# A change to a kernel

A Trainium2 kernel in raw Bass. Each change is traced through the code before it is run; then its result is given, and at the end why.

## The inputs

From the reference program:

~~~python
D_MODEL = 2048
BATCH = 1
SEQ = 256
DEPTH = 1
MIX_WIDTH = D_MODEL
DA_WIDTH = MIX_WIDTH // 2
RW_WIDTH = MIX_WIDTH - DA_WIDTH
DA_HEADS = 8
DA_V_DIM = DA_WIDTH // DA_HEADS
DA_QK_DIM = DA_V_DIM // 2
RW_HEAD_SIZE = 64
RW_HEADS = RW_WIDTH // RW_HEAD_SIZE
RW_DECAY_LORA = 64
RW_A_LORA = 64
RW_GATE_LORA = 160
IN_COLS = 3 * DA_WIDTH + 3 * RW_WIDTH
Q_BLOCK = 128
N_GROUPS = 4
EXPERTS_PER_GROUP = 8
N_EXPERTS = N_GROUPS * EXPERTS_PER_GROUP
TOP_K_IN_GROUP = 2
D_EXPERT = 512
MOE_BLOCK = 128
NORM_EPS = 1e-6
LN_X_EPS = 64e-5
kernel_name = 'hybrid_diffattn_rwkv7_hmoe'
_drawn_inputs = setup_inputs
def setup_inputs(seed: int = 0) -> dict:
    key = jax.random.key(seed)
    keys = iter(jax.random.split(key, 48))
    def nrm(shape, scale):
        return scale * jax.random.normal(next(keys), shape, jnp.float32)
    def uni(shape, lo, hi):
        return jax.random.uniform(next(keys), shape, jnp.float32, lo, hi)
    L, D = DEPTH, D_MODEL
    return {
        'x': nrm((BATCH, SEQ, D), 1.0),
        'g_mix': 1.0 + nrm((L, D), 0.02),
        'w_in': nrm((L, D, IN_COLS), D ** -0.5),
        'w_out': nrm((L, MIX_WIDTH, D), MIX_WIDTH ** -0.5),
        'da_lambda_q1': nrm((L, DA_QK_DIM), 0.1),
        'da_lambda_k1': nrm((L, DA_QK_DIM), 0.1),
        'da_lambda_q2': nrm((L, DA_QK_DIM), 0.1),
        'da_lambda_k2': nrm((L, DA_QK_DIM), 0.1),
        'da_subln_g': 1.0 + nrm((L, DA_V_DIM), 0.02),
        'rw_mu_x': uni((L, 3, D), 0.0, 1.0),
        'rw_mu_rkv': uni((L, 3, RW_WIDTH), 0.0, 1.0),
        'rw_w0': uni((L, RW_WIDTH), -2.5, 0.5),
        'rw_w1': nrm((L, D, RW_DECAY_LORA), D ** -0.5),
        'rw_w2': nrm((L, RW_DECAY_LORA, RW_WIDTH), 0.3 * RW_DECAY_LORA ** -0.5),
        'rw_a0': nrm((L, RW_WIDTH), 0.1),
        'rw_a1': nrm((L, D, RW_A_LORA), D ** -0.5),
        'rw_a2': nrm((L, RW_A_LORA, RW_WIDTH), 0.5 * RW_A_LORA ** -0.5),
        'rw_g1': nrm((L, D, RW_GATE_LORA), D ** -0.5),
        'rw_g2': nrm((L, RW_GATE_LORA, RW_WIDTH), RW_GATE_LORA ** -0.5),
        'rw_k_k': 0.85 + nrm((L, RW_WIDTH), 0.02),
        'rw_k_a': 1.0 + nrm((L, RW_WIDTH), 0.02),
        'rw_r_k': nrm((L, RW_HEADS, RW_HEAD_SIZE), 0.1),
        'rw_ln_w': 1.0 + nrm((L, RW_WIDTH), 0.02),
        'rw_ln_b': nrm((L, RW_WIDTH), 0.01),
        'g_ffn': 1.0 + nrm((L, D), 0.02),
        'moe_w_group': nrm((L, D, N_GROUPS), D ** -0.5),
        'moe_b_group': nrm((L, N_GROUPS), 0.01),
        'moe_w_expert': nrm((L, D, N_EXPERTS), D ** -0.5),
        'moe_b_expert': nrm((L, N_GROUPS, EXPERTS_PER_GROUP), 0.01),
        'moe_w_gate': nrm((L, N_EXPERTS, D, D_EXPERT), D ** -0.5),
        'moe_w_up': nrm((L, N_EXPERTS, D, D_EXPERT), D ** -0.5),
        'moe_w_down': nrm((L, N_EXPERTS, D_EXPERT, D), D_EXPERT ** -0.5),
        'g_final': 1.0 + nrm((D,), 0.02),
    }
def setup_inputs(seed=0):
    import zlib
    import numpy as np
    out = dict(_drawn_inputs(seed))
    spreads = {}
    factors = {'rw_k_k': 29.907,
     'rw_k_a': 3.26,
     'rw_ln_w': 4.867,
     'rw_ln_b': 17.551,
     'moe_b_group': 24.093,
     'moe_b_expert': 15.145,
     'g_final': 7.539,
     'da_lambda_k1': 4.476,
     'da_lambda_q2': 4.53,
     'da_subln_g': 8.0,
     'g_ffn': 3.457}
    for name, (base, spread) in spreads.items():
        noise = np.random.default_rng([zlib.crc32(name.encode()), seed]).standard_normal(out[name].shape)
        drawn = base * np.exp(spread * noise) if base else spread * noise
        out[name] = __import__('jax').numpy.asarray(drawn.astype(out[name].dtype))
    for name, factor in factors.items():
        out[name] = (out[name] * factor).astype(out[name].dtype)
    return out
~~~

## The kernel

This version passes the check below. Parts that the changes do not touch are left out, as marked.

~~~python
import math
from contextlib import ExitStack
import concourse.bass as bass
from concourse import mybir
ALU = mybir.AluOpType
ACT = mybir.ActivationFunctionType
AX = mybir.AxisListType
F32 = mybir.dt.float32
I32 = mybir.dt.int32
P = 128
S = 256
D = 2048
TT = S // P
L = 64
NC = S // L
KT = D // P
CW = 512
MW = D // 2
MT = MW // P
# ... lines 20 to 32 left out
        self.eng, self.sem, self.start, self.base, self.n = eng, sem, 0, 0, 0
    def mark(self, ins):
        ins.then_inc(self.sem, 1)
        self.n += 1
    def join(self):
        self.eng.wait_ge(self.sem, self.base + self.n)
# ... lines 39 to 44 left out
def one(p):
    return slice(p, p + 1) if isinstance(p, int) else bass.ds(p, 1)
def bcast(ap, n):
    return ap.unsqueeze(2).broadcast_to([ap.shape[0], ap.shape[1], n])
def hybrid_layer(nc, x, g_mix, w_in, w_out, da_lambda_q1, da_lambda_k1, da_lambda_q2, da_lambda_k2, da_subln_g,
# ... lines 50 to 52 left out
    with ExitStack() as ctx:
        def sb(name, shape, dt=F32):
            return ctx.enter_context(nc.sbuf_tensor(name, shape, dt))
        def sem(name):
            return ctx.enter_context(nc.semaphore(name))
        ps = ctx.enter_context(nc.psum_tensor("ps", [P, 8, CW], F32))
# ... lines 59 to 61 left out
        oT = sb("oT", [P, KT, S])[:, :, :]
        wk = sb("wk", [P, 5376])
        ident = sb("ident", [P, P])
        same16 = sb("same16", [P, P])
        same32 = sb("same32", [P, P])
        same64 = sb("same64", [P, P])
        cross64 = sb("cross64", [P, P])
        causal = sb("causal", [P, 2, P])
# ... lines 70 to 76 stand in the diff
            n = 1
            for k in shape:
# ... lines 79 to 83 left out
        def work(off, *shape):
            n = 1
            for k in shape:
                n *= k
            v = wk[:, off:off + n]
            if len(shape) == 2:
                v = v.rearrange("p (a b) -> p a b", a=shape[0])
            if len(shape) == 3:
                v = v.rearrange("p (a b c) -> p a b c", a=shape[0], b=shape[1])
            return v, off + n
        eslot = [ring[:, s * ESLOT:(s + 1) * ESLOT] for s in range(ESLOTS)]
        o = ESLOTS * ESLOT
        projR, o = area(o, 3 * MT, S)
        attn_area = o
        projA, o = area(o, 3 * MT, S)
        lw, o = area(o, MT, S)
        asig, o = area(o, MT, S)
        gate, o = area(o, MT, S)
        otok, o = area(o, TT * MT, P)
        mixB, _ = area(o, KT, S)
        kk, o = area(o, MT, S)
        tmp, o = area(o, MT, S)
# ... lines 106 to 121 left out
        before = otok.rearrange("p a b -> p (a b)")[:, MW:MW + 4 * S].rearrange("p (a b) -> p a b", a=4)
        V_GMIX, V_MUX, V_MU, V_W0, V_A0 = 0, 16, 64, 88, 96
        V_KK, V_KA, V_RK, V_LNW, V_LNB, V_SUB = 104, 112, 120, 128, 136, 144
        NA_ROWS, NB_ROWS = 104, 41
        def col(c, n=1):
            return vec[:, c:c + n]
        def pcol(t, c, p):
            return t[:, one(p + c)]
        amats, ARs, Kts, Bts, rkrs, tokss, TuFs = ([None, None] for _ in range(7))
        q = 0
        for par in range(2):
            amats[par], q = work(q, NC, 4, L)
        ARin, q = work(q, NC, 2, L)
        for par in range(2):
# ... lines 136 to 139 left out
        vst, q = work(q, S)
        assert q <= 5376
        spare = otok.rearrange("p a b -> p (a b)")
        for par in range(2):
# ... lines 144 to 151 left out
        tmpf = tmp.rearrange("p a b -> p (a b)")
        Rs, SA, Hs = tmpf[:, 0:L], tmpf[:, L:2 * L], [tmpf[:, 2 * L:3 * L], tmpf[:, 3 * L:4 * L]]
# ... lines 154 to 177 stand in the diff
        eps6 = small[:, 6:7]
        epsln = small[:, 7:8]
# ... lines 180 to 183 left out
        omka = small[:, 16:24]
# ... lines 185 to 190 stand in the diff
        s_rows = sem("vector_rows_landed")
# ... lines 192 to 213 left out
        s_nst = sem("kk_norms_rooted")
        r_g = sem("pair_decay_summed")
        r_e = sem("pair_decay_exps")
        r_h = sem("pair_state_scales")
        r_prep = sem("pair_factors_ready")
        r_vst = sem("pair_v_staged")
        r_arc = sem("pair_factors_copied")
# ... lines 221 to 223 left out
        r_bn = sem("pair_bonus_ready")
# ... lines 225 to 234 left out
        r_tk = sem("pair_turned")
# ... lines 236 to 239 left out
        r_y = sem("pair_outputs_done")
        r_yv = sem("pair_outputs_copied_first_head")
        r_yw = sem("pair_outputs_copied_second_head")
        s_pa = sem("qkv_block_projected")
        s_paA = sem("qkv_block_copied")
        s_mean = sem("group_mean_done")
# ... lines 246 to 258 stand in the diff
        t_mx = sem("head_max_ready")
        t_p = sem("head_exps_ready")
        t_a = sem("head_weights_ready")
        t_at = sem("head_weights_turned")
        t_ata = sem("head_weights_turned_copied")
        t_o = sem("head_output_done")
        t_ov = sem("head_output_copied")
        t_osq = sem("head_output_squared")
        s_uo = sem("out_block_done")
        s_uov = sem("out_block_added")
# ... lines 269 to 407 left out
        RB = 3 * MW // CW
# ... lines 409 to 414 stand in the diff
            for v, n in group:
                if len(v.shape) == 3:
                    v = v.rearrange("a b c -> a (b c)")
                eng.dma_start(dst[at:at + n, :], v.rearrange("a (k p) -> (a k) p", p=P)).then_inc(s_rows, 16)
# ... lines 419 to 421 left out
        def _(sp):
            def load_rkv(n, first=False):
                for kq in range(4):
                    if not first:
                        sp.wait_ge(s_free, n * 4 + (kq - 3))
                    sp.dma_start(eslot[kq].rearrange("p (k n) -> p k n", k=KQ),
                                 w_in_t[:, kq * KQ:(kq + 1) * KQ, bass.ds(n * CW + RW0, CW)]).then_inc(s_ring[kq], 16)
# ... lines 429 to 453 left out
            sp.wait_ge(r_yv, MT + 1)
            sp.wait_ge(r_yw, MT + 1)
# ... lines 456 to 459 left out
            sp.dma_start(br[:, 0:NG], moe_b_group.broadcast_to([P, NG])).then_inc(m_lr, 16)
            sp.dma_start(br[:, NG:NG + NE], moe_b_expert.rearrange("a g n -> a (g n)").broadcast_to([P, NE])).then_inc(m_lr, 16)
# ... lines 462 to 464 left out
            sp.dma_start(gvec, g_ffn.broadcast_to([P, D])).then_inc(m_gv, 16)
            def load_chunk(s, e, j, done):
# ... lines 467 to 473 stand in the diff
                               m_ring[(n + LEAD) % MSLOTS])
# ... lines 475 to 481 left out
            with sp.Fori(0, 7) as i:
                for q in range(MSLOTS, MSLOTS + 4 * CHUNKS):
                    sp.wait_ge(m_read, i * (4 * CHUNKS) + (q - MSLOTS + 1))
                    if q % CHUNKS == 4:
                        sp.sem_inc(m_turn, 1)
# ... lines 487 to 494 left out
            with sp.If(units > 0):
                with sp.Fori(0, UNITS) as u:
                    with sp.If(units > u):
                        e = sp.value_load(unit_i[0:1, bass.ds(u, 1)], min_val=0, max_val=NE - 1)
                        sp.wait_ge(m_read, u * CHUNKS + NE * CHUNKS)
                        sp.sem_inc(m_turn, 1)
                        for j in range(CHUNKS):
                            load_chunk(j, bass.ds(e, 1), j, m_more)
                    sp.sem_inc(m_turn, 1)
# ... lines 504 to 509 left out
        def _(pool):
# ... lines 511 to 517 stand in the diff
            g.memset(epsln, 64e-5).then_inc(s_mask, 1)
            own.join()
            own.mark(g.affine_select(out=ident[:, :], in_=ident[:, :], compare_op=ALU.not_equal, fill=1.0,
# ... lines 521 to 533 left out
            lo, hi = slice(0, L), slice(L, P)
            own.mark(g.tensor_tensor(mask2[:, :, :], causal[:, :, lo], same64[:, lo].unsqueeze(1).broadcast_to([P, 2, L]), ALU.mult))
# ... lines 536 to 542 stand in the diff
            own.mark(g.tensor_tensor(cross64[:, lo], cross64[:, lo], cross64[:, hi], ALU.add))
# ... lines 544 to 546 left out
            own.mark(g.tensor_tensor(same32[:, lo], same32[:, lo], same32[:, hi], ALU.add))
# ... lines 548 to 590 stand in the diff
            for h in range(MT):
                own.mark(g.memset(slopes[:, h:h + 1], 8.0 * 2.0 ** (-(h + 1))))
# ... lines 593 to 595 left out
            own.mark(g.affine_select(out=dist[:, 0:P], in_=dist[:, 0:P], compare_op=ALU.is_ge, fill=NEG, base=0,
                                     pattern=[[-1, P]], channel_multiplier=1))
# ... lines 598 to 606 stand in the diff
            g.tensor_copy(iota4, iotai).then_inc(m_io, 1)
# ... lines 608 to 611 left out
        def _(pe):
# ... lines 613 to 751 left out
            def solve(p, par, k):
# ... lines 753 to 777 left out
                else:
# ... lines 779 to 794 left out
                    if c == NC - 1:
                        last.then_inc(r_y, 1)
            def project(p, par, step):
                for i in (2 * step, 2 * step + 1):
                    c, kq, half = i // 8, i // 2 % 4, i % 2
                    if c == 0 and half == 0:
# ... lines 801 to 808 stand in the diff
                                  start=(kq == 0 and k == 0), stop=(kq == 3 and k == KQ - 1))
# ... lines 810 to 814 left out
            pe.sem_inc(r_y, 1)
            for i in range(16):
                c, kq = i // 4, i % 4
                if i == 4:
                    pe.wait_ge(s_prA, 4 * RB)
# ... lines 820 to 826 left out
                if c == 0:
                    pe.wait_ge(s_ring[kq], (RB - 1) * 16 + 16)
                if kq == 0:
                    if c < 2:
                        pe.wait_ge(s_nst, c + 3)
                    else:
                        pe.wait_ge(s_prA, 4 * RB + c - 1)
# ... lines 834 to 839 left out
                elif kq == 3:
# ... lines 841 to 846 stand in the diff
                    solve(p, par, k)
                    if more:
                        if k == 0:
                            products(q, qar)
                        elif k == 1:
                            bonus(q, qar)
                        elif k < 10:
                            inverse(q, k - 2)
                        elif k == 10:
                            turn_vb(q, qar)
# ... lines 857 to 886 stand in the diff
                    if t == 0:
                        pe.wait_ge(s_ring[s], uses)
                    wv = eslot[s].rearrange("p (k n) -> p k n", k=4)
                    for k in range(4):
                        last = mm(ps[:, 4 + t, :], oT[:, half * MT + 4 * u + k, t * P:(t + 1) * P], wv[:, k, :],
                                  start=(u == 0 and k == 0), stop=(u == 1 and k == 3))
                    if t == 1:
# ... lines 894 to 924 stand in the diff
                    last = pe.transpose(ps[:, m // 2, (m % 2) * S + t * P:(m % 2) * S + (t + 1) * P],
                                        otok[:, t * MT + m, :], ident[:, :])
# ... lines 927 to 1073 left out
        def _(act):
# ... lines 1075 to 1142 left out
            def power(q, n):
                act.wait_ge(r_sq, q * 4 + n + 1)
                width = (L, 2 * L, 2 * L)[n]
                a.copy(Wm[second, :, :], ps[second, 2, 0:NC * width].rearrange("p (c t) -> p c t", c=NC)[:, :, 0:L]).then_inc(r_sqa, 1)
# ... lines 1147 to 1184 left out
            def solve_copy(p, par, k):
                c, phase = k // 3, k % 3
                act.wait_ge(r_s, p * 11 + k + 1)
                at = ps[second, 5, phase * L:(phase + 1) * L]
                if phase < 2:
                    a.copy((Rs, SA)[phase][second, :], at).then_inc(r_sw, 1)
                else:
                    a.activation(Hs[(c + 1) % 2][second, :], at, ACT.Copy, scale=hscs[par][second, c:c + 1]).then_inc(r_sw, 1)
            def qkv_copy(p, par, c):
                if c < 2:
                    act.wait_ge(s_pa, p * 2 + c + 1)
# ... lines 1196 to 1201 stand in the diff
                    if k < 11:
                        solve_copy(p, par, k)
                    if more and 2 <= k < 5:
# ... lines 1205 to 1210 stand in the diff
                        merge(q, k // 2 - 3)
                    if more and k == 10:
                        token_vb(q, qar)
                    if prep and k == 10:
                        act.wait_ge(r_sv, p * 11 + 9)
                        state_scales(par)
                if more:
                    token_k(q, qar)
                act.wait_ge(r_y, p + 2)
                a.copy(oT[second, one(p + MT), :], ps[second, 3, 0:S]).then_inc(r_yw, 1)
# ... lines 1221 to 1253 stand in the diff
                act.wait_ge(s_ot, b + 1)
                a.activation(oT[:, 2 * b:2 * b + 2, :].rearrange("p a b -> p (a b)"), ps[:, b, :], ACT.Copy,
                             scale=subg).then_inc(s_oT, 1)
            act.sem_inc(m_add, 4)
            act.sem_inc(m_ss, 1)
            act.sem_inc(m_ya, 1)
            act.sem_inc(m_yv, 1)
            for n in range(2 * D // CW):
                j, t = n // 2, n % 2
                act.wait_ge(s_uov, MT + 2 + n + 1)
                act.wait_ge(m_ss, n + 1)
                a.activation(scratch, res[:, t, j * CW:(j + 1) * CW], ACT.Square,
                             accum_out=ssb[:, t, j:j + 1]).then_inc(m_ss, 1)
# ... lines 1267 to 1339 left out
        def _(dve):
# ... lines 1341 to 1377 left out
            def mix_block(n):
                dve.wait_ge(s_prA, 4 * n + 8)
                src = projR[:, 4 * n:4 * n + 4, :]
                own.join()
                own.mark(v.tensor_tensor(before[:, :, 1:S], src[:, :, 0:S - 1], src[:, :, 1:S], ALU.subtract))
                own.mark(v.tensor_scalar(before[:, :, 0:1], src[:, :, 0:1], -1.0, None, ALU.mult))
                own.join()
                for m in range(4):
                    own.mark(v.scalar_tensor_tensor(src[:, m, :], before[:, m, :], col(V_MU + 4 * n + m), src[:, m, :],
                                                    ALU.mult, ALU.add))
# ... lines 1388 to 1393 left out
            for b in range(4):
                two = slice(2 * b, 2 * b + 2)
# ... lines 1396 to 1418 stand in the diff
                own.mark(v.tensor_tensor_scan(Gs[:, :], again[:, :], lwf[:, at], 0.0, ALU.mult, ALU.add))
                own.join()
                own.mark(v.tensor_copy(gm, chunks(Gs[:, :])[:, :, 31]))
                own.join()
                own.mark(v.tensor_tensor(chunks(Gs[:, :]), chunks(Gs[:, :]), bcast(gm, L), ALU.subtract))
                own.join()
                own.mark(v.tensor_tensor(Gp[:, :], Gs[:, :], lwf[:, at], ALU.subtract))
                if not first:
                    dve.wait_ge(r_h, n)
                own.mark(v.tensor_tensor(hsa, chunks(Gs[:, :])[:, 0:NC - 1, L - 1], gm[:, 1:NC], ALU.add))
                own.join()
                dve.sem_inc(r_g, 1)
# ... lines 1431 to 1480 left out
            def power(q, n):
                dve.wait_ge(r_sq, q * 4 + n + 1)
                own.mark(v.tensor_copy(Wm[first, :, :], (left if n else plain)(ps[first, 0, :])))
                if n:
                    own.mark(add_half(0, right))
                dve.wait_ge(r_sqa, q * 3 + n + 1)
                own.join()
                v.transpose(Um, Wm).then_inc(r_xt, 1)
                if n:
                    add_half(1, right).then_inc(r_upv, 1)
            def inverse_step(q, n):
                if n == 2:
                    dve.wait_ge(r_sq, q * 4 + 4)
                else:
                    dve.wait_ge(r_up, q * 2 + 1)
                own.mark(add_half(0, plain))
                own.mark(add_half(1, plain))
                own.join()
                dve.sem_inc(r_upv, 1)
                v.transpose(Tu, Tm).then_inc(r_tu, 1)
            def whole_inverse(q, par):
                dve.wait_ge(r_up, q * 2 + 2)
                dve.wait_ge(r_tu, q * 2 + 2)
                for h, rows in enumerate((first, second)):
# ... lines 1505 to 1534 stand in the diff
                at = ps[first, 4, phase * L:(phase + 1) * L]
                if phase < 2:
                    v.tensor_copy((Rs, SA)[phase][first, :], at).then_inc(r_sv, 1)
                else:
                    if c == 0:
                        dve.wait_ge(r_h, p + 1)
                    v.tensor_scalar(Hs[(c + 1) % 2][first, :], at, hscs[par][first, c:c + 1], None, ALU.mult).then_inc(r_sv, 1)
            def pair(p, par, more=True, prep=True):
                q, qar = p + 1, 1 - par
                for k in range(12):
# ... lines 1545 to 1558 left out
                    if prep:
                        if k == 4:
                            decay_sums(p + 2)
                        elif k == 6:
# ... lines 1563 to 1593 stand in the diff
                if t == 0:
                    dve.wait_ge(s_uo, j + 1)
                else:
# ... lines 1597 to 1612 stand in the diff
                r2 = rsm.rearrange("p (t c) -> p t c", c=2)[:, :, 1]
                own.mark(v.tensor_scalar(r2, r2, nlam, None, ALU.mult))
                own.join()
                for t, cs in enumerate((slice(0, P), slice(P, 3 * P))):
                    own.mark(v.tensor_scalar(pw[:, 1, cs], pw[:, 1, cs], rsm[:, 2 * t + 1:2 * t + 2], None, ALU.mult))
                own.join()
                v.scalar_tensor_tensor(aw[:, 0:P], pw[:, 0, 0:P], rsm[:, 0:1], pw[:, 1, 0:P], ALU.mult,
# ... lines 1620 to 1637 stand in the diff
                                ALU.mult).then_inc(s_oT, 1)
# ... lines 1639 to 1645 left out
            for n in range(2 * D // CW):
# ... lines 1647 to 1651 left out
                at = res[:, t, j * CW:(j + 1) * CW]
# ... lines 1653 to 1822 left out
    for i, (shape, dtype) in enumerate(_OUTS):
# ... lines 1824 to 1829 left out
~~~

## The check

Each version is built for the chip and then run in the instruction-level simulator with its race detector on. The run must end, and the outputs must be finite and agree with the reference within bounds. A version can fail by a data race, a semaphore race, a deadlock, NaN or inf, wrong values, a read of memory that it has not written, or a refusal by the build. The simulator fills memory that was never written with NaN and refuses most reads of bytes that still belong to an earlier tile.

## Change 1, to the kernel above

~~~diff
--- before.py
+++ after.py
@@ -70,7 +70,6 @@
         mask2 = sb("mask2", [P, 2, L])
         again = sb("again", [P, S])
         ones = sb("ones", [P, P])
-        headcol = sb("headcol", [P, 2 * (2 * MT) - 2])
         vec = sb("vec", [P, 161])
         small = sb("small", [P, 48])
         def area(off, *shape):
@@ -154,24 +153,24 @@
         Gs = sb("Gs", [P, S])
         Gp = sb("Gp", [P, S])
         E2 = sb("E2", [P, S])
-        spread = lw.rearrange("p a b -> p (a b)")[0:2 * MT, 0:MT * P]
         gm = small[:, 32:32 + NC]
         hsa = small[:, 36:36 + NC - 1]
         hscs = [small[:, 39:39 + NC - 1], small[:, 42:42 + NC - 1]]
-        q1, q = work(0, S)
-        k1, q = work(q, S)
-        v1, q = work(q, S)
-        vtok, q = work(q, TT, P)
+        vtoks, pws = [None, None], [None, None]
+        q = 0
+        for par in range(2):
+            vtoks[par], q = work(q, TT, P)
+            pws[par], q = work(q, 2, 3 * P)
         sc, q = work(q, 2, 3 * P)
         aw, q = work(q, 3 * P)
         aT, q = work(q, 3, P)
-        pw, q = work(q, 2, 3 * P)
-        dist, q = work(q, 3 * P)
-        slopes, q = work(q, MT)
-        disti = pw[:, 0, :].bitcast(I32)
+        dist, disti = tmpf[:, 4 * S:4 * S + 3 * P], tmpf[:, 6 * S:6 * S + 3 * P].bitcast(I32)
+        slopes = tmpf[:, 4 * S + 3 * P:4 * S + 3 * P + MT]
         mx, q = work(q, 4)
         rsm, q = work(q, 4)
-        ssm, q = work(q, 4)
+        ssms = [None, None]
+        for par in range(2):
+            ssms[par], q = work(q, 4)
         ssq, q = work(q, 2 * MT)
         rst, q = work(q, 2 * MT)
         nlam = small[:, 5:6]
@@ -185,6 +184,7 @@
         subg = small[:, 24:25]
         rs2 = small[:, 28:30]
         osq, q = work(q, P)
+        assert q <= 4764
         s_const = sem("constants_made")
         s_mask = sem("masks_made")
         s_x = [sem(f"x_tile_landed_{t}") for t in range(TT)]
@@ -246,13 +246,10 @@
         s_cen = sem("group_centred")
         s_csq = sem("group_squared")
         s_var = sem("group_variance_done")
+        s_vo = sem("group_variance_copied")
         s_gsd = sem("group_std_ready")
-        s_grs = sem("group_factors_ready")
-        s_gbc = sem("group_factors_spread")
-        s_spr = sem("spreading_matrix_made")
-        s_bg = sem("gated_bonus_ready")
+        s_bg = sem("bonus_shifted")
         s_rw = sem("rwkv_output_ready")
-        t_st = sem("head_staged")
         t_vt = sem("head_v_turned")
         t_vta = sem("head_v_token_major")
         t_sc = sem("head_scores_done")
@@ -409,6 +406,7 @@
         WO = 4 * RB + 4 * MT
         ROW_LOADS = 11
         DIST_STEPS = 2 + MT + 3
+        HALVES = (4, 6, 7, 9, 10, 12, 13, 14)
         xn = oT.rearrange("p k s -> p (k s)").rearrange("p (t d) -> p t d", t=TT)
         def load_rows(eng, dst, group):
             at = 0
@@ -467,7 +465,7 @@
                 w, part_ = (wg_t, wu_t, wg_t, wu_t, wd_t, wd_t)[j], (0, 0, 1, 1, 0, 1)[j]
                 sp.dma_start(mslot(s, 1, MSLOT), w[:, e, part_, :]).then_inc(done, 16)
             sp.wait_ge(s_oT, 4)
-            sp.wait_ge(s_rw, 1)
+            sp.wait_ge(s_rw, MT)
             def first_chunks(a, b):
                 for n in range(a, b):
                     load_chunk((n + LEAD) % MSLOTS, slice(n // CHUNKS, n // CHUNKS + 1), n % CHUNKS,
@@ -511,7 +509,6 @@
             g = nc.gpsimd
             own = Tally(pool, s_const)
             own.mark(g.memset(ident[:, :], 0.0))
-            own.mark(g.memset(headcol[:, :], 0.0))
             for m in (same16, same32, same64, ones):
                 own.mark(g.memset(m[:, :], 1.0))
             g.memset(eps6, 1e-6).then_inc(s_mask, 1)
@@ -536,7 +533,6 @@
             own.mark(g.tensor_tensor(again[:, 0:P].rearrange("p (a b) -> p a b", a=2), causal[:, :, hi],
                                      same64[:, hi].unsqueeze(1).broadcast_to([P, 2, L]), ALU.mult))
             own.mark(g.tensor_tensor(cross64[:, :], same64[:, :], same32[:, :], ALU.subtract))
-            own.mark(g.tensor_copy(headcol[:, 2 * MT - 2:2 * MT].unsqueeze(2), same64[:, :].rearrange("p (h c) -> p h c", h=2)[:, :, 0:1]))
             own.join()
             own.mark(g.tensor_tensor(same32[:, :], same32[:, :], same16[:, :], ALU.subtract))
             own.mark(g.tensor_tensor(mask2[:, :, :], mask2[:, :, :], again[:, 0:P].rearrange("p (a b) -> p a b", a=2), ALU.add))
@@ -548,43 +544,34 @@
             own.join()
             own.mark(g.memset(again[:, :].rearrange("p (c t) -> p c t", t=L)[:, :, 0:1], 0.0))
             g.tensor_tensor(same16[:, hi], ident[:, lo], ident[:, hi], ALU.add).then_inc(s_mask, 1)
-            def stage_v(n, first=False):
+            def stage_v(n):
                 pool.wait_ge(r_prep, n + 1)
-                if not first:
-                    pool.wait_ge(r_tk, n * 2 - 1)
-                g.tensor_copy(vst, projR[:, one(n + 2 * MT), :]).then_inc(r_vst, 1)
+                pool.wait_ge(r_tk, n * 2 - 1)
+                g.tensor_copy(vst, projR[:, n + 2 * MT, :]).then_inc(r_vst, 1)
             def copy_factors(n, par):
                 pool.wait_ge(r_prep, n + 1)
-                pool.wait_ge(r_y, n)
+                if n:
+                    pool.wait_ge(r_y, n)
                 g.tensor_copy(ARs[par], ARin).then_inc(r_arc, 1)
             def cross_blocks(n, par):
                 pool.wait_ge(r_am, n * 4 + 4)
                 for dst, m in ((C1, m32), (C2, m64)):
                     g.tensor_tensor(dst, amats[par][:, :, 0, :], m.unsqueeze(1).broadcast_to([P, NC, L]),
                                     ALU.mult).then_inc(r_c, 1)
-            def pair(n, par):
+            def shift_bonus(n):
+                pool.wait_ge(r_bn, n + 1)
+                at = projR[:, 2 * MT + n, :]
+                g.tensor_scalar(at, at, col(V_LNB + n), None, ALU.add).then_inc(s_bg, 1)
+            copy_factors(0, 0)
+            pool.wait_ge(r_g, 2)
+            g.tensor_copy(vst, projR[:, 2 * MT, :]).then_inc(r_vst, 1)
+            cross_blocks(0, 0)
+            shift_bonus(0)
+            for n in range(1, MT):
                 stage_v(n)
-                copy_factors(n, par)
-                cross_blocks(n, par)
-            stage_v(0, first=True)
-            pool.wait_ge(r_prep, 1)
-            g.tensor_copy(ARs[0], ARin).then_inc(r_arc, 1)
-            cross_blocks(0, 0)
-            for n in range(1, MT):
-                pair(n, n % 2)
-            pool.wait_ge(r_yv, MT + 1)
-            pool.wait_ge(r_yw, MT + 1)
-            pool.wait_ge(s_paA, 3 * MT + 3)
-            def stage(h):
-                for j, dst in enumerate((q1, k1, v1)):
-                    g.tensor_copy(dst, projA[:, bass.ds(h + j * MT, 1), :]).then_inc(t_st, 1)
-            stage(0)
-            for m in range(MT):
-                bonus = projR[:, 2 * MT + m, :]
-                g.tensor_scalar(bonus, bonus, col(V_LNB + m), None, ALU.add).then_inc(s_bg, 1)
-            pool.wait_ge(s_bg, MT)
-            bonus = projR[:, 2 * MT:3 * MT, :]
-            g.tensor_tensor(bonus, bonus, gate, ALU.mult).then_inc(s_bg, 1)
+                copy_factors(n, n % 2)
+                cross_blocks(n, n % 2)
+                shift_bonus(n)
             own = Tally(pool, s_dist)
             own.mark(g.iota(disti[:, 0:P], pattern=[[1, P]], base=0, channel_multiplier=-1))
             own.mark(g.iota(disti[:, P:3 * P], pattern=[[1, 2 * P]], base=-P, channel_multiplier=-1))
@@ -598,9 +585,6 @@
             own.mark(g.affine_select(out=dist[:, P:3 * P], in_=dist[:, P:3 * P], compare_op=ALU.is_ge, fill=NEG,
                                      base=P, pattern=[[-1, 2 * P]], channel_multiplier=1))
             assert own.n == DIST_STEPS
-            with pool.Fori(1, MT) as h:
-                pool.wait_ge(t_sc, h * 2)
-                stage(h)
             pool.wait_ge(s_on, TT)
             g.iota(iotai, pattern=[[0, G4], [1, B]], base=1, channel_multiplier=0).then_inc(m_io, 1)
             pool.wait_ge(m_io, 1)
@@ -801,8 +785,12 @@
                         pe.wait_ge(s_ring[kq], p * 16 + (16 * RB + 16))
                     if kq == 0 and half == 0:
                         pe.wait_ge(s_paA, p * 3 + c + 2)
-                        if c == 1:
+                        if p == 0 and c == 1:
                             pe.wait_ge(s_prA, 4 * RB + 4)
+                        if p > 1 and c == 0:
+                            pe.wait_ge(s_vo, p - 1)
+                        if p > 0 and c == 2:
+                            pe.wait_ge(s_cen, p)
                     wv = eslot[kq][:, 0:KQ * QC].rearrange("p (k n) -> p k n", k=KQ)
                     for k in (2 * half, 2 * half + 1):
                         last = mm(ps[:, 6 + (par + c) % 2, 0:S], wv[:, k, c * P:(c + 1) * P], xT[:, kq * KQ + k, :],
@@ -841,6 +829,11 @@
                     last.then_inc(s_pr, 1)
             turn_k(0, 0)
             pe.wait_ge(s_prA, 4 * RB + 3)
+            def group_mean(m, bank, at):
+                mm(ps[:, bank, at:at + S], same64[:, :], oT[:, MT + m, :], start=True, stop=True).then_inc(s_mean, 1)
+            def group_variance(m, bank, at):
+                pe.wait_ge(s_csq, m + 1)
+                mm(ps[:, bank, at:at + S], same64[:, :], projR[:, m, :], start=True, stop=True).then_inc(s_var, 1)
             def pair(p, par, more=True):
                 q, qar = p + 1, 1 - par
                 for k in range(12):
@@ -857,30 +850,14 @@
                         else:
                             turn_k(q, qar)
                     project(p, par, k)
+                    if p and k == 5:
+                        pe.wait_ge(s_paA, p * 3 + 4)
+                        group_mean(p - 1, 6 + par, S)
+                    if p and k == 9:
+                        pe.wait_ge(s_paA, p * 3 + 5)
+                        group_variance(p - 1, 7 - par, S)
             for p in range(MT):
                 pair(p, p % 2, more=(p < MT - 1))
-            pe.wait_ge(r_yv, MT + 1)
-            pe.wait_ge(r_yw, MT + 1)
-            pe.wait_ge(s_paA, 3 * MT + 3)
-            for m in range(MT):
-                last = mm(ps[:, m // 2, (m % 2) * S:(m % 2 + 1) * S], same64[:, :], oT[:, MT + m, :], start=True, stop=True)
-                if m % 2:
-                    last.then_inc(s_mean, 1)
-            heads16 = headcol.shape[1] // 2 + 1
-            for m in range(MT):
-                if m % 2 == 0:
-                    pe.wait_ge(s_csq, m // 2 + 1)
-                last = mm(ps[0:heads16, 4, 0:S], headcol[:, heads16 - 2 - 2 * m:2 * heads16 - 2 - 2 * m], tmp[:, m, :],
-                          start=(m == 0), stop=(m == MT - 1))
-            last.then_inc(s_var, 1)
-            pe.wait_ge(s_grs, 1)
-            pe.wait_ge(s_spr, 1)
-            for m in range(MT):
-                last = mm(ps[:, 4 + m // 2, (m % 2) * S:(m % 2 + 1) * S],
-                          spread[:, m * P:(m + 1) * P],
-                          Gs[0:heads16, :], start=True, stop=True)
-                if m % 2:
-                    last.then_inc(s_gbc, 1)
             def out_tile(jbase, jj, t, half, uses, parts=(0, 1)):
                 for u in parts:
                     s = 2 * jj + u
@@ -894,31 +871,61 @@
                         last.then_inc(s_free, 1)
                 if t == 0:
                     last.then_inc(s_uo, 1)
-            def rwkv_tile(n, parts):
-                if n == 0:
-                    pe.wait_ge(s_rw, 1)
-                pe.wait_ge(s_uov, n + 1)
-                out_tile(0, n // 2 % 2, n % 2, 1, 16 * (RB + MT + 1 + n // 4), parts)
-            pe.wait_ge(s_cen, 4)
+            def rwkv_half(n, part):
+                if n < 2:
+                    pe.wait_ge(s_rw, (MT // 2, MT)[part])
+                if part == 0:
+                    pe.wait_ge(s_uov, n + 1)
+                out_tile(0, n // 2 % 2, n % 2, 1, 16 * (RB + MT + 1 + n // 4), (part,))
+            halves = [(0, 0), (1, 0), (0, 1), (1, 1)] + [(n, part) for n in range(2, MT) for part in range(2)]
+            done = [0]
+            def rwkv_halves(upto):
+                for n, part in halves[done[0]:upto]:
+                    rwkv_half(n, part)
+                done[0] = upto
+            def scores(h):
+                if h > 1:
+                    pe.wait_ge(t_ata, h - 1)
+                for t in range(TT):
+                    last = pe.transpose(ps[:, 6, t * P:(t + 1) * P], projA[:, 2 * MT + h, t * P:(t + 1) * P], ident[:, :])
+                last.then_inc(t_vt, 1)
+                if h > 1:
+                    pe.wait_ge(t_mx, h - 1)
+                for c, rows in enumerate(heads):
+                    bank = 2 * (h % 2) + c
+                    mm(ps[:, bank, 0:P], projA[rows, h, 0:P], projA[rows, MT + h, 0:P], start=True, stop=True)
+                    mm(ps[:, bank, P:3 * P], projA[rows, h, P:2 * P], projA[rows, MT + h, :],
+                       start=True, stop=True).then_inc(t_sc, 1)
+            def attend(h):
+                pe.wait_ge(t_a, h * 2 + 2)
+                pe.wait_ge(t_vta, min(h + 2, MT))
+                for n in range(3):
+                    last = pe.transpose(ps[:, 6, n * P:(n + 1) * P], aw[:, n * P:(n + 1) * P], ident[:, :])
+                last.then_inc(t_at, 1)
+                vtok = vtoks[h % 2]
+                if h:
+                    pe.wait_ge(t_ov, h)
+                pe.wait_ge(t_ata, h + 1)
+                mm(ps[:, 7, 0:P], aT[:, 0, :], vtok[:, 0, :], start=True, stop=True)
+                mm(ps[:, 7, P:2 * P], aT[:, 1, :], vtok[:, 0, :], start=True, stop=False)
+                mm(ps[:, 7, P:2 * P], aT[:, 2, :], vtok[:, 1, :], start=False, stop=True).then_inc(t_o, 1)
+            pe.wait_ge(r_yv, MT + 1)
+            pe.wait_ge(r_yw, MT + 1)
+            group_mean(MT - 1, 2, 0)
+            pe.wait_ge(s_paA, 3 * MT + 3)
+            pe.wait_ge(s_vo, MT - 1)
+            scores(0)
+            rwkv_halves(1)
+            group_variance(MT - 1, 3, 0)
+            rwkv_halves(2)
+            pe.wait_ge(s_vo, MT)
+            scores(1)
             for h in range(MT):
-                pe.wait_ge(t_st, h * 3 + 3)
-                for t in range(TT):
-                    last = pe.transpose(ps[:, 2, t * P:(t + 1) * P], v1[:, t * P:(t + 1) * P], ident[:, :])
-                last.then_inc(t_vt, 1)
-                for c, rows in enumerate(heads):
-                    mm(ps[:, c, 0:P], q1[rows, 0:P], k1[rows, 0:P], start=True, stop=True)
-                    mm(ps[:, c, P:3 * P], q1[rows, P:2 * P], k1[rows, :], start=True, stop=True).then_inc(t_sc, 1)
-                rwkv_tile(h, (0, 1) if h < MT - 1 else (0,))
-                pe.wait_ge(t_a, h * 2 + 2)
-                for n in range(3):
-                    last = pe.transpose(ps[:, 3, n * P:(n + 1) * P], aw[:, n * P:(n + 1) * P], ident[:, :])
-                last.then_inc(t_at, 1)
-                pe.wait_ge(t_vta, h + 1)
-                pe.wait_ge(t_ata, h + 1)
-                mm(ps[:, 6, 0:P], aT[:, 0, :], vtok[:, 0, :], start=True, stop=True)
-                mm(ps[:, 6, P:2 * P], aT[:, 1, :], vtok[:, 0, :], start=True, stop=False)
-                mm(ps[:, 6, P:2 * P], aT[:, 2, :], vtok[:, 1, :], start=False, stop=True).then_inc(t_o, 1)
-            rwkv_tile(MT - 1, (1,))
+                rwkv_halves(HALVES[h])
+                attend(h)
+                if h + 2 < MT:
+                    scores(h + 2)
+            rwkv_halves(2 * MT)
             pe.wait_ge(s_on, TT)
             for m in range(MT):
                 for t in range(TT):
@@ -1196,6 +1203,13 @@
                 else:
                     act.wait_ge(s_free, p * 4 + (4 * RB + 4))
                 a.copy(projA[:, one(p * 3 + c), :], ps[:, 6 + (par + c) % 2, 0:S]).then_inc(s_paA, 1)
+            def group_squares(m):
+                act.wait_ge(s_cen, m + 1)
+                a.activation(projR[:, m, :], oT[:, MT + m, :], ACT.Square).then_inc(s_csq, 1)
+            def group_std(m):
+                act.wait_ge(s_vo, m + 1)
+                at = projR[:, MT + m, :]
+                a.activation(at, at, ACT.Sqrt).then_inc(s_gsd, 1)
             def pair(p, par, more=True, prep=True):
                 q, qar = p + 1, 1 - par
                 for k in range(12):
@@ -1205,6 +1219,10 @@
                         power(q, k - 2)
                     if k in (4, 8):
                         qkv_copy(p, par, k // 4 - 1)
+                    if p > 1 and k == 1:
+                        group_std(p - 2)
+                    if p and k == 7:
+                        group_squares(p - 1)
                     if prep and k == 5:
                         exps(p + 2)
                     if more and k in (6, 8):
@@ -1221,33 +1239,37 @@
                 qkv_copy(p, par, 2)
             for p in range(MT):
                 pair(p, p % 2, more=(p < MT - 1), prep=(p < MT - 2))
-            for b in range(4):
-                act.wait_ge(s_cen, b + 1)
-                a.activation(tmp[:, 2 * b:2 * b + 2, :], oT[:, MT + 2 * b:MT + 2 * b + 2, :], ACT.Square).then_inc(s_csq, 1)
-            act.wait_ge(r_yv, MT + 1)
-            a.copy(spread.rearrange("p (h c) -> p h c", c=64), ident[0:2 * MT, 0:2 * MT].unsqueeze(2)
-                   .broadcast_to([2 * MT, 2 * MT, 64])).then_inc(s_spr, 1)
-            act.wait_ge(s_var, 1)
-            a.activation(Gs[0:2 * MT, :], ps[0:2 * MT, 4, 0:S], ACT.Sqrt, bias=epsln[0:2 * MT, :],
-                         scale=1.0 / 64).then_inc(s_gsd, 1)
-            act.sem_inc(t_osq, 1)
-            act.sem_inc(s_uov, 2)
-            with act.Fori(0, MT) as h:
+            def head_v(h):
                 act.wait_ge(t_vt, h + 1)
-                a.copy(vtok.rearrange("p a b -> p (a b)"), ps[:, 2, 0:S]).then_inc(t_vta, 1)
+                a.copy(vtoks[h % 2].rearrange("p a b -> p (a b)"), ps[:, 6, 0:S]).then_inc(t_vta, 1)
+            def head_exps(h):
                 act.wait_ge(t_mx, h + 1)
+                pw, ssm = pws[h % 2], ssms[h % 2]
                 for t, cs in enumerate((slice(0, P), slice(P, 3 * P))):
                     for c in range(2):
                         last = a.activation(pw[:, c, cs], sc[:, c, cs], ACT.Exp, bias=mx[:, 2 * t + c:2 * t + c + 1],
                                             scale=0.125, accum_out=ssm[:, 2 * t + c:2 * t + c + 1])
                 last.then_inc(t_p, 1)
+            act.sem_inc(t_osq, 1)
+            act.sem_inc(s_uov, 2)
+            group_std(MT - 2)
+            head_v(0)
+            group_squares(MT - 1)
+            group_std(MT - 1)
+            head_exps(0)
+            head_v(1)
+            head_exps(1)
+            for h in range(MT):
                 act.wait_ge(t_at, h + 1)
-                a.copy(aT.rearrange("p a b -> p (a b)"), ps[:, 3, 0:3 * P]).then_inc(t_ata, 1)
+                a.copy(aT.rearrange("p a b -> p (a b)"), ps[:, 6, 0:3 * P]).then_inc(t_ata, 1)
+                if h + 2 < MT:
+                    head_v(h + 2)
                 act.wait_ge(t_ov, h + 1)
                 for t in range(TT):
                     act.wait_ge(t_osq, h * 2 + (t + 1))
-                    a.activation(osq, otok[:, bass.ds(h + t * MT, 1), :], ACT.Square,
-                                 accum_out=ssq[:, bass.ds(h + t * MT, 1)]).then_inc(t_osq, 1)
+                    a.activation(osq, otok[:, h + t * MT, :], ACT.Square, accum_out=ssq[:, h + t * MT:h + t * MT + 1]).then_inc(t_osq, 1)
+                if h + 2 < MT:
+                    head_exps(h + 2)
             act.wait_ge(t_osq, 2 * MT + 1)
             a.activation(rst, ssq, ACT.Sqrt, bias=eps6, scale=1.0 / P).then_inc(s_sst, 1)
             for b in (1, 3):
@@ -1396,23 +1418,23 @@
                 v.tensor_tensor(tmp[:, two, :], kk[:, two, :], kk[:, two, :], ALU.mult).then_inc(s_sq, 1)
             dve.wait_ge(s_l3, 3 * MT)
             own.mark(v.tensor_scalar(lw, lw, -DECAY, None, ALU.mult))
-            mix_block(4)
-            def unit_keys(b):
-                two = slice(2 * b, 2 * b + 2)
-                dve.wait_ge(s_nst, b + 1)
-                own.mark(v.tensor_scalar(tmp[:, two, :], tmp[:, two, :], 1e-12, None, ALU.max))
-                own.join()
-                own.mark(v.reciprocal(tmp[:, two, :], tmp[:, two, :]))
-                own.join()
-                own.mark(v.tensor_tensor(kk[:, two, :], kk[:, two, :], tmp[:, two, :], ALU.mult))
+            def key_norms(m):
+                dve.wait_ge(s_nst, m // 2 + 1)
+                own.mark(v.tensor_scalar(tmp[:, m, :], tmp[:, m, :], 1e-12, None, ALU.max))
+                own.join()
+                own.mark(v.reciprocal(tmp[:, m, :], tmp[:, m, :]))
+            def unit_keys(m):
+                own.join()
+                own.mark(v.tensor_tensor(kk[:, m, :], kk[:, m, :], tmp[:, m, :], ALU.mult))
                 own.join()
             def mix_last(m):
                 dve.wait_ge(s_prA, 4 * RB + m + 1)
-                src = projR[:, 4 * (RB - 1) + m, :]
-                own.mark(v.tensor_tensor(before[:, m, 1:S], src[:, 0:S - 1], src[:, 1:S], ALU.subtract))
-                own.mark(v.tensor_scalar(before[:, m, 0:1], src[:, 0:1], -1.0, None, ALU.mult))
-                own.join()
-                own.mark(v.scalar_tensor_tensor(src, before[:, m, :], col(V_MU + 4 * (RB - 1) + m), src, ALU.mult, ALU.add))
+                src, was = projR[:, 4 * (RB - 1) + m, :], before[:, 3, :]
+                own.join()
+                own.mark(v.tensor_tensor(was[:, 1:S], src[:, 0:S - 1], src[:, 1:S], ALU.subtract))
+                own.mark(v.tensor_scalar(was[:, 0:1], src[:, 0:1], -1.0, None, ALU.mult))
+                own.join()
+                own.mark(v.scalar_tensor_tensor(src, was, col(V_MU + 4 * (RB - 1) + m), src, ALU.mult, ALU.add))
             def decay_sums(n, first=False):
                 lwf = lw.rearrange("p a b -> p (a b)")
                 at = slice(n * S, n * S + S) if isinstance(n, int) else bass.ds(n * S, S)
@@ -1505,30 +1527,47 @@
                     last = v.tensor_tensor(TuFs[par][rows, :, :], Tu[rows, :, :], plain(ps[rows, 2 * h, :]), ALU.add)
                 last.then_inc(r_upv, 1)
             dve.sem_inc(r_yv, 1)
+            key_norms(0)
             unit_keys(0)
             decay_sums(0, first=True)
             plain_factors(0, 0)
             decayed_factors(0, 0, first=True)
-            decay_sums(1)
+            mix_block(4)
             mask_products(0, 0)
             triangles(0, 0)
+            decay_sums(1)
             bonus(0, 0)
             power(0, 0)
+            key_norms(1)
+            power(0, 1)
+            unit_keys(1)
             plain_factors(1, 1)
-            power(0, 1)
+            power(0, 2)
+            inverse_step(0, 2)
             decayed_factors(1, 1)
-            power(0, 2)
-            mix_last(0)
-            inverse_step(0, 2)
-            unit_keys(1)
-            mix_last(1)
             inverse_step(0, 3)
+            whole_inverse(0, 0)
+            key_norms(2)
             unit_keys(2)
-            unit_keys(3)
-            whole_inverse(0, 0)
-            mix_last(2)
-            mix_last(3)
-            own.join()
+            def centre(m, bank, at):
+                dve.wait_ge(s_mean, m + 1)
+                y = oT[:, MT + m, :]
+                v.scalar_tensor_tensor(y, ps[:, bank, at:at + S], -1.0 / L, y, ALU.mult, ALU.add).then_inc(s_cen, 1)
+            def variance(m, bank, at):
+                dve.wait_ge(s_var, m + 1)
+                v.tensor_scalar(projR[:, MT + m, :], ps[:, bank, at:at + S], 1.0 / L, 64e-5, ALU.mult, ALU.add).then_inc(s_vo, 1)
+            def group_factors(m):
+                dve.wait_ge(s_gsd, m + 1)
+                own.mark(v.reciprocal(projR[:, MT + m, :], projR[:, MT + m, :]))
+            def group_output(m):
+                y = oT[:, MT + m, :]
+                own.join()
+                own.mark(v.tensor_tensor(y, y, projR[:, MT + m, :], ALU.mult))
+                dve.wait_ge(s_bg, m + 1)
+                own.join()
+                own.mark(v.scalar_tensor_tensor(y, y, col(V_LNW + m), projR[:, 2 * MT + m, :], ALU.mult, ALU.add))
+                own.join()
+                v.tensor_tensor(y, y, gate[:, m, :], ALU.mult).then_inc(s_rw, 1)
             def solve_copy(p, par, k):
                 c, phase = k // 3, k % 3
                 dve.wait_ge(r_s, p * 11 + k + 1)
@@ -1563,31 +1602,27 @@
                             plain_factors(p + 2, par)
                         elif k == 8:
                             decayed_factors(p + 2, par)
+                    if p and k == 6:
+                        centre(p - 1, 6 + par, S)
+                    if p and k == 10:
+                        variance(p - 1, 7 - par, S)
+                    if k == 9:
+                        if p > 1:
+                            group_factors(p - 2)
+                        else:
+                            mix_last(2 * p)
+                    if k == 10 and p + 3 < MT:
+                        key_norms(p + 3)
                 dve.wait_ge(r_y, p + 2)
                 v.tensor_copy(oT[first, one(p + MT), :], ps[first, 1, 0:S].unsqueeze(1)).then_inc(r_yv, 1)
+                if p + 3 < MT:
+                    unit_keys(p + 3)
+                if p > 1:
+                    group_output(p - 2)
+                else:
+                    mix_last(2 * p + 1)
             for p in range(MT):
                 pair(p, p % 2, more=(p < MT - 1), prep=(p < MT - 2))
-            for m in range(MT):
-                own.mark(v.tensor_scalar(kk[:, m, :], gate[:, m, :], col(V_LNW + m), None, ALU.mult))
-            for b in range(4):
-                y = oT[:, MT + 2 * b:MT + 2 * b + 2, :]
-                dve.wait_ge(s_mean, b + 1)
-                v.scalar_tensor_tensor(y, ps[:, b, :].rearrange("p (a b) -> p a b", a=2), -1.0 / 64, y,
-                                       ALU.mult, ALU.add).then_inc(s_cen, 1)
-            y = oT[:, MT:2 * MT, :]
-            own.join()
-            dve.wait_ge(s_csq, 4)
-            own.mark(v.tensor_tensor(y, y, kk, ALU.mult))
-            dve.wait_ge(s_gsd, 1)
-            v.reciprocal(Gs[0:2 * MT, :], Gs[0:2 * MT, :]).then_inc(s_grs, 1)
-            own.join()
-            for b in range(4):
-                yb = oT[:, MT + 2 * b:MT + 2 * b + 2, :]
-                dve.wait_ge(s_gbc, b + 1)
-                own.mark(v.tensor_tensor(yb, yb, ps[:, 4 + b, :].rearrange("p (a b) -> p a b", a=2), ALU.mult))
-            own.join()
-            dve.wait_ge(s_bg, MT + 1)
-            v.tensor_tensor(y, y, projR[:, 2 * MT:3 * MT, :], ALU.add).then_inc(s_rw, 1)
             dve.wait_ge(s_dist, DIST_STEPS)
             def add_rwkv_tile(n):
                 t, j = n % 2, n // 2
@@ -1597,16 +1632,20 @@
                     dve.wait_ge(s_free, WO + 2 * j + 2)
                 at = res[:, t, j * CW:(j + 1) * CW]
                 v.tensor_tensor(at, at, ps[:, 4 + t, :], ALU.add).then_inc(s_uov, 1)
-            for h in range(MT):
+            def head_max(h):
+                if h:
+                    dve.wait_ge(t_p, h)
                 for c in range(2):
                     dve.wait_ge(t_sc, h * 2 + c + 1)
-                    own.mark(v.scalar_tensor_tensor(sc[:, c, :], dist, slopes[:, h:h + 1], ps[:, c, 0:3 * P],
+                    own.mark(v.scalar_tensor_tensor(sc[:, c, :], dist, slopes[:, h:h + 1], ps[:, 2 * (h % 2) + c, 0:3 * P],
                                                     ALU.mult, ALU.add))
                 own.join()
                 own.mark(v.tensor_reduce(mx[:, 0:2], sc[:, :, 0:P], AX.X, ALU.max))
                 own.mark(v.tensor_reduce(mx[:, 2:4], sc[:, :, P:3 * P], AX.X, ALU.max))
                 own.join()
                 v.tensor_scalar(mx, mx, -0.125, None, ALU.mult).then_inc(t_mx, 1)
+            def head_weights(h):
+                pw, ssm = pws[h % 2], ssms[h % 2]
                 dve.wait_ge(t_p, h + 1)
                 own.mark(v.reciprocal(rsm, ssm))
                 own.join()
@@ -1620,18 +1659,38 @@
                                        ALU.add).then_inc(t_a, 1)
                 v.scalar_tensor_tensor(aw[:, P:3 * P], pw[:, 0, P:3 * P], rsm[:, 2:3], pw[:, 1, P:3 * P], ALU.mult,
                                        ALU.add).then_inc(t_a, 1)
-                if h < MT - 1:
-                    add_rwkv_tile(h)
+            def head_output(h):
                 dve.wait_ge(t_o, h + 1)
                 v.tensor_copy(otok.rearrange("p (t h) d -> p t h d", t=TT)[:, :, h:h + 1, :],
-                              ps[:, 6, 0:S].rearrange("p (t d) -> p t d", t=TT).unsqueeze(2)).then_inc(t_ov, 1)
+                              ps[:, 7, 0:S].rearrange("p (t d) -> p t d", t=TT).unsqueeze(2)).then_inc(t_ov, 1)
+            added = [0]
+            def add_tiles(upto):
+                for n in range(added[0], upto):
+                    add_rwkv_tile(n)
+                added[0] = upto
+            centre(MT - 1, 2, 0)
+            head_max(0)
+            group_factors(MT - 2)
+            group_output(MT - 2)
+            variance(MT - 1, 3, 0)
+            group_factors(MT - 1)
+            group_output(MT - 1)
+            head_max(1)
+            head_weights(0)
+            for h in range(1, MT + 1):
+                head_output(h - 1)
+                add_tiles(HALVES[h - 1] // 2)
+                if h + 1 < MT:
+                    head_max(h + 1)
+                if h < MT:
+                    head_weights(h)
             dve.wait_ge(s_sst, 1)
             own.mark(v.reciprocal(rst, rst))
             own.join()
             for t in range(TT):
                 ot = otok[:, t * MT:(t + 1) * MT, :]
                 v.tensor_tensor(ot, ot, bcast(rst[:, t * MT:(t + 1) * MT], P), ALU.mult).then_inc(s_on, 1)
-            add_rwkv_tile(MT - 1)
+            add_tiles(MT)
             for b in (0, 2):
                 dve.wait_ge(s_ot, b + 1)
                 v.tensor_scalar(oT[:, 2 * b:2 * b + 2, :].rearrange("p a b -> p (a b)"), ps[:, b, :], subg, None,
~~~

### Trace

1. Diff in order:
 - `headcol` and `spread` are dropped. `vtoks`, `pws` and `ssms` are doubled in `wk`. `dist`, `disti` and `slopes` move to `tmpf`. `assert q <= 4764` is added.
 - `s_vo` replaces `s_grs`, `s_gbc` and `s_spr`; `t_st` goes; `HALVES` is new.
 - SP waits `s_rw` at MT.
 - Pool: the per-head staging goes and `shift_bonus(n)` runs per pair.
 - PE: group mean and variance run inside pairs in banks 6/7, upper half. Output tiles are split into halves. `scores`/`attend` use banks 0-3, 6 and 7.
 - ACT: `group_squares`, `group_std`, `head_v`, `head_exps`.
 - DVE: `key_norms`, `unit_keys` and `mix_last` are spread out. `centre`, `variance`, `group_factors` and `group_output` are new. The head loop is pipelined, with `add_tiles`.

2. Work area. Sizes: vtok 256, pw 768, twice = 2048; sc 768 -> 2816; aw 384 -> 3200; aT 384 -> 3584; mx, rsm, two ssm -> 3600; ssq, rst -> 3632; osq -> 3760. This satisfies 4764 and 5376. The first attention writes (`head_v(0)`, `head_max(0)`) follow `t_vt`/`t_sc`, and PE issues those after `pe.wait_ge(r_yv, MT + 1)` and `r_yw`, so pair 7 has finished with `amats[1]`.

3. `dist` lies in tmp rows 4-5 and `disti` in rows 6-7. Are the key norms still there? `unit_keys(7)` is issued at the end of pair 4. Pool reaches the iota only after `shift_bonus(7)`, which waits `r_bn` at 8. The bonus for factor set 7 follows that set's preparation, which needs its unit keys. Closed.

4. Banks 6/7 in pair p, par=p%2. `project` uses 6+par for c=0 and 2, and 7-par for c=1. c=0 runs over steps 0-3, c=1 over 4-7, c=2 over 8-11. `s_paA` stands at 3p+c+4 after copy c.
 - Mean at k=5 in bank 6+par waits 3p+4, so c=0 has been copied. c=2 then waits `s_cen` at p, which is `centre(p-1)`.
 - Variance at k=9 in bank 7-par waits 3p+5, so c=1 has been copied. The next pair's c=0 is in that same bank and waits `s_vo` at (p+1)-1=p, which is `variance(p-1)`.
 - Last trip: p=7 puts variance 6 in bank 6, and `scores(0)` waits `s_vo` 7 and `s_paA` 27.
 No start flag clears an open group, since a bank is entered only between groups. The Trainium skill's PSUM page says that `first_mm` clears the bank's bits and not its data, so a completed sum in the other half stays readable.

5. In-place chain for m. `centre` writes oT, and `group_squares` waits `s_cen` before writing projR row m. PE waits `s_csq` and `variance` waits `s_var`. `group_std` waits `s_vo` and the reciprocal waits `s_gsd`. `group_output` waits `s_bg`, then makes 1 increment of `s_rw` per m, total 8. SP's and PE's `s_rw` waits of 8 can be met.

6. `mix_last` uses `before[:, 3, :]`, otok columns 1792-2047, during pairs 0 and 1. Does a `spare` buffer lie there? The allocation lines are left out, so this stays open. Its outputs, projR 20-23, are complete by the end of pair 1, ahead of `r_prep` 5 made in pair 2.

7. Score banks. `scores(1)` uses banks 2 and 3, where mean 7 and variance 7 stood. It waits `s_vo` at 8, and DVE runs `centre(7)` before `variance(7)`. `scores(2)` reuses banks 0/1 after `t_mx` 1. Bank 6 alternates: `head_v` reads v before `attend` transposes, by `t_vta` at min(h+2, 8); `scores(h+2)` waits `t_ata` at h+1. Bank 7 waits `t_ov` at h. `vtoks[h%2]` is rewritten by `head_v(h+2)` after `t_vt` h+3, which PE issues after the matmuls of `attend(h)`. Closed.

8. Single `aw`, `sc`, `mx`. `head_max(h)` waits `t_p` at h before rewriting `sc`. `head_weights(h)` rewrites `aw` after `head_output(h-1)` has waited `t_o` h, after the transposes. Closed.

9. Output halves. `out_tile` ends, outside `for u in parts`, with `if t == 0: last.then_inc(s_uo, 1)`. Formerly every even tile was one call with both parts; only n=7 (t=1) was split. Counts then: n=0,2,4,6 gave `s_uo`=4. Now `rwkv_half` calls `out_tile(..., (part,))` twice per tile. Trips: (0,0) -> 1, (1,0) none, (0,1) -> 2, (1,1) none; tile 2 -> 3, 4; tile 4 -> 5, 6; tile 6 -> 7, 8. The total is 8, not 4.

10. Does that hurt the RWKV adds? DVE's `add_rwkv_tile(0)` waits `s_uo` 1, met after half a tile. But it comes after `head_output(0)`, which waits `t_o` 1 from `attend(0)`, issued after `rwkv_halves(4)`. The TensorE page of the Trainium skill says that matmuls complete in program order, so both halves are done. Middle: h=5, HALVES[4]=10, upto 5, tile 4 complete by half 10. Last in loop: 14 -> tiles 0-6 complete. Tile 7 uses `s_free`. These adds are ordered by `t_o` and not by `s_uo`.

11. The attention half of the output projection has no such cover. PE again uses the output banks 4/5, and DVE's `for n in range(2 * D // CW)` adds eight tiles in `at = res[:, t, j * CW:(j + 1) * CW]`. ACT expects `s_uov` at MT+2+n+1. The wait lines ahead of the add are left out, but they are unchanged and belong to code where `s_uo` stood at 4 here and `out_tile` raised it once per even tile. A wait guarding tile j through `s_uo` therefore needs 4+j+1 = 5, 6, 7, 8. After step 9 the count is already 8, so all four are met before the first attention tile is multiplied.

12. Does another line hold DVE there? PE must wait for `s_oT` and then run the k-loop into bank 4; DVE's last `s_oT` increment comes just before its add loop. Nothing printed orders DVE's read of `ps[:, 4, :]` after PE's write. The PSUM page of the Trainium skill says that a TensorE write and a VectorE access in one bank and quadrant together raise a collision.

13. Forecast: the pair-side overlaps and the semaphore counts of the head pipeline hold, and no cycle appears. The fault weighing most is the doubled `s_uo`. It lets DVE read bank 4 unordered with PE's attention-half matmuls, and stale sums would follow. The increments come from one engine in order, so the first report is an unordered PSUM access and not a semaphore race. The remaining doubt is the unprinted wait and the placement in step 6.

Verdict before the run: it fails with a data race (chance of passing: 10 in 100).

### Result

The version failed with a data race.

~~~text
PsumBankConflict: PSUM bank conflict (core 0): PE WRITE(ps) and the earlier DVE READ(ps) both use PSUM bank 4, partitions 0-31, and nothing orders them: the earlier instruction is DVE instruction #719 and engine PE is only synchronized with DVE instructions through #715.
Prior Instruction I-7152 : DVE TensorTensor wait:S[out_block_done]>=5 out=[dt.float32@res_set:[[4096, 128], [1, 512]]] in=[dt.float32@res_set:[[4096, 128], [1, 512]], dt.float32@ps_set+2048:[[4096, 128], [1, 512]]] op=AluOpType.add  update:S[out_block_added]++1
Current Instruction I-3631 :  PE Matmult wait:S[early_slot_landed_0]>=272 out=[dt.float32@ps_set+2048:[[4096, 128], [1, 512]]] in=[dt.float32@ring_set:[[32768, 128], [1, 512]], dt.float32@oT_set:[[4096, 128], [1, 128]]] start_tensor_calc=True stop_tensor_calc=False tile_size=(128, 128) tile_position=(0, 0) 
~~~

## Trying a fix

Step 9 found it: `s_uo` (`out_block_done`) is raised for each half of an even tile. It stands at 8, so DVE #719's wait for 5 passes early and its bank 4 read is unordered with PE's I-3631. A repair must count one increment per finished tile, at its last half.

~~~diff
--- before.py
+++ after.py
@@ -870,5 +870,5 @@
                     if t == 1:
                         last.then_inc(s_free, 1)
-                if t == 0:
+                if t == 0 and 1 in parts:
                     last.then_inc(s_uo, 1)
             def rwkv_half(n, part):
~~~

Only the closing half of tiles 0, 2, 4 and 6 raises `s_uo`, so it stands at 4 before the attention half, and the wait for 5 needs that half's first tile. `HALVES[h] // 2` never asks DVE for a tile whose second half comes after `attend(h)`, so no cycle arises; `s_free` still counts each odd-tile half. Calls with both parts keep their increment. The remaining risk is a fault in the later part, which the stop hid. Chance of passing: 87 in 100.

The patched version passed the check.

The run confirms that the data race is gone and that the check finds no other fault behind it; the patched version was not run on a chip. The patch cures the fault and gives up no overlap. "A repair must count one increment per finished tile" is too strict: odd tiles count through `s_free`, and raising the waits on `s_uo` to match would also do, though the attention waits stand in left-out lines.

## Why change 1 failed

A wait for a count guards a tile only if the increments made before that tile leave the count below it. The rule comes from the code's own counts. Before the change, each even RWKV tile was one call of `out_tile` with both parts, which kept the count low enough. A chip would be harmed (not run): DVE can add a stale RWKV sum to `res`, or collide with TensorE in the bank.

The trace in hindsight. The forecast was right, with the right cause. Steps 9 and 11 decided it, and both hold. Step 11 rested on a wait in left-out lines; the printed `wait:S[out_block_done]>=5` settles it. The patched version differs from the failing one only in the increment's condition, so the placement of `before[:, 3, :]`, left open in step 6, raised no report in the simulator.

To carry over. When a call that signals completion is split into parts, recount that semaphore over the whole program and check every later wait on it, including waits of a later phase that reuses the same counter.
